# A change to a kernel

A Trainium2 kernel in raw Bass. Each change is traced through the code before it is run; then its result is given, and at the end why.

## The inputs

From the reference program:

~~~python
D_MODEL = 1024
BATCH = 1
SEQ = 256
DEPTH = 1
CHUNK = 64
DN_HEADS = 4
DN_DK = 128
DN_DV = 128
CONV_K = 4
SB_HEADS = 8
SB_DH = 64
SB_BLOCK = 128
N_EXPERTS = 16
N_GROUPS = 4
EXPERTS_PER_GROUP = N_EXPERTS // N_GROUPS
TOP_K = 2
D_FF_EXPERT = 512
LN_EPS = 1e-5
RMS_EPS = 1e-6
DEEPNORM_ALPHA = (2 * DEPTH) ** 0.25
DEEPNORM_BETA = (8 * DEPTH) ** -0.25
DN_WIDTH = DN_HEADS * DN_DK
DN_VWIDTH = DN_HEADS * DN_DV
SB_WIDTH = SB_HEADS * SB_DH
IN_WIDTHS = (DN_WIDTH, DN_WIDTH, DN_VWIDTH, DN_VWIDTH, DN_HEADS, DN_HEADS,
             SB_WIDTH, SB_WIDTH, SB_WIDTH, D_MODEL, D_MODEL)
D_IN = sum(IN_WIDTHS)
kernel_name = 'hybrid_deltanet_stickbreaking_grouped_moe'
_drawn_inputs = setup_inputs
def setup_inputs(seed: int = 0) -> dict:
    key = jax.random.key(seed)
    ks = jax.random.split(key, 20)
    f32 = jnp.float32
    def nrm(k, shape, scale):
        return jax.random.normal(k, shape, f32) * scale
    conv_ch = 2 * DN_WIDTH + DN_VWIDTH
    dt = jnp.exp(jax.random.uniform(ks[4], (DEPTH, DN_HEADS), f32, math.log(1e-3), math.log(1e-1)))
    return {
        'x': nrm(ks[0], (BATCH, SEQ, D_MODEL), 1.0),
        'w_in': nrm(ks[1], (DEPTH, D_MODEL, D_IN), D_MODEL ** -0.5),
        'conv_w': nrm(ks[2], (DEPTH, CONV_K, conv_ch), CONV_K ** -0.5),
        'dn_a_log': jnp.log(jax.random.uniform(ks[3], (DEPTH, DN_HEADS), f32, 1.0, 16.0)),
        'dn_dt_bias': dt + jnp.log(-jnp.expm1(-dt)),
        'dn_norm_w': 1.0 + nrm(ks[5], (DEPTH, DN_DV), 0.02),
        'p_a': nrm(ks[6], (DEPTH, DN_VWIDTH, D_MODEL), DN_VWIDTH ** -0.5),
        'p_b': nrm(ks[7], (DEPTH, SB_WIDTH, D_MODEL), SB_WIDTH ** -0.5),
        'w_out': nrm(ks[8], (DEPTH, D_MODEL, D_MODEL), DEEPNORM_BETA * D_MODEL ** -0.5),
        'ln1_g': 1.0 + nrm(ks[9], (DEPTH, D_MODEL), 0.02),
        'ln1_b': nrm(ks[10], (DEPTH, D_MODEL), 0.02),
        'w_router': nrm(ks[11], (D_MODEL, N_EXPERTS), D_MODEL ** -0.5),
        'router_bias': nrm(ks[12], (N_EXPERTS,), 0.01),
        'w_gate': nrm(ks[13], (DEPTH, N_EXPERTS, D_MODEL, D_FF_EXPERT), D_MODEL ** -0.5),
        'w_up': nrm(ks[14], (DEPTH, N_EXPERTS, D_MODEL, D_FF_EXPERT), D_MODEL ** -0.5),
        'w_down': nrm(ks[15], (DEPTH, N_EXPERTS, D_FF_EXPERT, D_MODEL), DEEPNORM_BETA * D_FF_EXPERT ** -0.5),
        'ln2_g': 1.0 + nrm(ks[16], (DEPTH, D_MODEL), 0.02),
        'ln2_b': nrm(ks[17], (DEPTH, D_MODEL), 0.02),
    }
def setup_inputs(seed=0):
    import zlib
    import numpy as np
    out = dict(_drawn_inputs(seed))
    spreads = {}
    factors = {'dn_norm_w': 4.445, 'ln2_g': 2.859, 'ln2_b': 2.874}
    for name, (base, spread) in spreads.items():
        noise = np.random.default_rng([zlib.crc32(name.encode()), seed]).standard_normal(out[name].shape)
        drawn = base * np.exp(spread * noise) if base else spread * noise
        out[name] = jnp.asarray(drawn.astype(out[name].dtype))
    for name, factor in factors.items():
        out[name] = (out[name] * factor).astype(out[name].dtype)
    return out
~~~

## The kernel

This version passes the check below. Parts that the changes do not touch are left out, as marked.

~~~python
from contextlib import ExitStack
import concourse.bass as bass
from concourse import mybir
import numpy as np
F32 = mybir.dt.float32
F32R = mybir.dt.float32r
I32 = mybir.dt.int32
ALU = mybir.AluOpType
ACT = mybir.ActivationFunctionType
AX_X = mybir.AxisListType.X
P = 128
D = 1024
KD = D // P
S = 256
TT = S // P
H = 4
# ... lines 17 to 19 left out
F = 512
KF = F // P
# ... lines 22 to 25 left out
NPASS_MAX = NG + 1
MASKED = -1e30
# ... lines 28 to 33 stand in the diff
NB = len(BLOCKS)
STICK_UNIT = 12
BA_COL = 2048
PB0, PA0, WO0 = 2 * NB, 2 * NB + 2, 2 * NB + 4
PRE = 2 * NB + 8
PASS = 2 * 3 * EPG
PASS_ORDER = [(0, 0), (0, 1), (1, 0), (1, 1), (0, 2), (2, 0), (2, 1), (1, 2), (3, 0), (3, 1), (2, 2), (3, 2)]
C_IDENT, C_TRIU, C_TRIL, C_ONES, C_NEG, C_LEV1 = (P * i for i in range(6))
C_LEV = C_LEV1 + P
C_SMALL = C_LEV + 7 * P
NCONST = C_SMALL + 16
# ... lines 45 to 70 left out
class Steps:
    def __init__(self, eng, sem):
        self.eng, self.sem, self.n = eng, sem, 0
    def then(self, ins):
        self.n += 1
        ins.then_inc(self.sem, 1)
        self.eng.wait_ge(self.sem, self.n)
def hybrid_moe_block(nc, consts, x, w_in, conv_w, dn_a_log, dn_dt_bias, dn_norm_w, p_a, p_b, w_out,
                     ln1_g, ln1_b, w_router, router_bias, w_gate, w_up, w_down, ln2_g, ln2_b, out):
    ctx = ExitStack()
    with ctx:
        def sem(name):
            return ctx.enter_context(nc.semaphore(name))
# ... lines 84 to 89 left out
        def place(name, shape, offset, dt=F32):
            return nc.alloc_sbuf_tensor_at(name, shape, dt, offset=offset)
        KB = 1024
        R_RAW, R_HI, R_LO = (region(NSLOT * 4 * HALF) for _ in range(3))
        R_X, R_QKV, R_CONV, R_Z = region(16 * KB), region(12 * KB), region(2 * H * (S + 4) * 4), region(4 * KB)
        R_SQ, R_SK, R_SV, R_GATE = region(4 * KB), region(4 * KB), region(4 * KB), region(16 * KB)
        R_B = [region(4 * KB) for _ in range(6)]
        R_STICK, R_CST, R_SMALL = region(9 * KB), region(NCONST * 4), region(4 * 600 + 64)
# ... lines 98 to 102 left out
        whi = place("whi", [P, NSLOT, HALF], R_HI, F32R)
        wlo = place("wlo", [P, NSLOT, HALF], R_LO, F32R)
        x0 = place("x0", [P, TT, D], R_GATE)
        xh = place("xh", [P, KD, S], R_X, F32R)
        xl = place("xl", [P, KD, S], R_X + 8 * KB, F32R)
        xres = place("xres", [P, TT, D], R_X)
# ... lines 109 to 111 left out
        raw = place("raw", [P, 2, H, S + 4], R_CONV)
# ... lines 113 to 118 left out
        LT = place("LT", [P, U, P], R_B[0])
        GB = place("GB", [P, U, P], R_B[0])
        T = place("T", [P, U, P], R_B[1])
# ... lines 122 to 127 stand in the diff
        QKT = place("QKT", [P, U, P], R_B[5])
        rn = place("rn", [P, 2 * U * P], R_B[1])
        sqq = place("sqq", [P, 2 * U * P], R_B[3])
        cwrow = place("cwrow", [P, P], R_B[3])
# ... lines 132 to 147 left out
        msum = place("msum", [P, 2, 2 * S], R_STICK + 4 * KB)
        mh = place("mh", [P, KD, S], R_GATE, F32R)
        ml = place("ml", [P, KD, S], R_GATE + 8 * KB, F32R)
        lnp = place("lnp", [P, 2, D], R_B[3])
        r2 = place("r2", [P, TT, D], R_B[0])
        SEL = place("SEL", [P, 5, TT, P], R_GATE)
        SELT = place("SELT", [P, 5, S], R_GATE + 5 * KB)
        selt_cur = place("selt_cur", [P, S], R_GATE + 10 * KB, F32R)
        spare = place("spare", [P, 512], R_SV)
        wr = place("wr", [P, KD, NE], R_SV + 2048)
        late = place("late", [P, NTABLE - NCONST], R_SV + 2560)
        xgh = place("xgh", [P, KD, P], R_QKV, F32R)
# ... lines 160 to 167 stand in the diff
        small = place("small", [P, 592], R_SMALL)
        small_i = place("small_i", [P, 8], R_SMALL + 4 * 592, I32)
        def c(at, n=P):
            return cst[:, at:at + n]
# ... lines 172 to 184 left out
        normw = cols(1)
        stats, mv, rstd = cols(4 * 6), cols(4), cols(2)
# ... lines 187 to 193 left out
        bank = [psum[:, i, :] for i in range(8)]
        def quads(t):
# ... lines 196 to 203 stand in the diff
        halves_used = sem("halves_used")
        xt_psum, xh_sb, xl_sb = sem("xt_psum"), sem("xh_sb"), sem("xl_sb")
        cw_psum, cw_sb, pads = sem("cw_psum"), sem("cw_sb"), sem("pads")
        proj_a, proj_sb = sem("proj_a"), sem("proj_sb")
        ba_psum, ba_sb = sem("ba_psum"), sem("ba_sb")
        conv_done, silu_done, sq_done = sem("conv_done"), sem("silu_done"), sem("sq_done")
        ss_psum, rn_done, qk_norm = sem("ss_psum"), sem("rn_done"), sem("qk_norm")
        gb_pre, gb_exp, g_sb = sem("gb_pre"), sem("gb_exp"), sem("g_sb")
        gc_psum, gc_sb, dif_sb, dec_exp, eg_done = (sem(n) for n in (
            "gc_psum", "gc_sb", "dif_sb", "dec_exp", "eg_done"))
        kk_psum, lq_sb, lt_psum, lt_sb, qkt_sb = (sem(n) for n in (
            "kk_psum", "lq_sb", "lt_psum", "lt_sb", "qkt_sb"))
        lev_mask, lev_y, lev_ysb, lev_p, lev_u, lev_tt, lev_t = (sem(n) for n in (
            "lev_mask", "lev_y", "lev_ysb", "lev_p", "lev_u", "lev_tt", "lev_t"))
        vk_psum, vb_sb = sem("vk_psum"), sem("vb_sb")
        u0_psum, u0_sb, s1_psum, s1_sb, ks_psum, r1_sb, qs_sb = (sem(n) for n in (
            "u0_psum", "u0_sb", "s1_psum", "s1_sb", "ks_psum", "r1_sb", "qs_sb"))
        vn_psum, vn_sb, o_psum, o_sb, osq_sb, rms_in, rms_done, on_sb = (sem(n) for n in (
            "vn_psum", "vn_sb", "o_psum", "o_sb", "osq_sb", "rms_in", "rms_done", "on_sb"))
        oat_psum, oah_sb, oal_sb = sem("oat_psum"), sem("oah_sb"), sem("oal_sb")
        z_psum, z_sb, z_masked, s_ln, s_sp, cs_psum, s_t, s_att, av_psum, obh_sb, obl_sb = (sem(n) for n in (
            "z_psum", "z_sb", "z_masked", "s_ln", "s_sp", "cs_psum", "s_t", "s_att", "av_psum", "obh_sb", "obl_sb"))
        pa_psum, pa_sb, pb_psum, msum_sb, mh_sb, ml_sb = (sem(n) for n in (
            "pa_psum", "pa_sb", "pb_psum", "msum_sb", "mh_sb", "ml_sb"))
        mix_psum, var1, rstd1, x1_sb, x1t_psum, x1t_sb = (sem(n) for n in ("mix_psum", "var1", "rstd1", "x1_sb", "x1t_psum", "x1t_sb"))
        lg_psum, aff_sb, r2_init, gsel_sb, rank_psum = (sem(n) for n in (
            "lg_psum", "aff_sb", "r2_init", "gsel_sb", "rank_psum"))
        npass_sb, sel_sb, selt_psum, selt_sb = (sem(n) for n in ("npass_sb", "sel_sb", "selt_psum", "selt_sb"))
        xg_psum, xgh_sb, xgl_sb, cur_sb, cg_sb = (sem(n) for n in ("xg_psum", "xgh_sb", "xgl_sb", "cur_sb", "cg_sb"))
        silu_sb, hid_sb, ht_psum, hth_sb, htl_sb = (sem(n) for n in ("silu_sb", "hid_sb", "ht_psum", "hth_sb", "htl_sb"))
        y_psum, yh_sb, yl_sb, sc_psum, sc_done = (sem(n) for n in ("y_psum", "yh_sb", "yl_sb", "sc_psum", "sc_done"))
        var2, rstd2, out_sb, out_done = sem("var2"), sem("rstd2"), sem("out_sb"), sem("out_done")
# ... lines 236 to 241 stand in the diff
        win_d, pa_d, pb_d, wout_d = (w.rearrange("l (k p) n -> (l p) k n", p=P) for w in (w_in, p_a, p_b, w_out))
        expert_d = [w_gate.rearrange("l e (p k) f -> (l e) p (k f)", k=KD),
                    w_up.rearrange("l e (p k) f -> (l e) p (k f)", k=KD),
                    w_down.rearrange("l e (p k) d -> (l e) p (k d)", k=KF)]
# ... lines 246 to 249 left out
        def s2(t, n):
            return t[:, n % NSLOT, :].rearrange("p (k n) -> p k n", k=2)
        def wait_split(eng, n, i=None):
            for lo_part in (lo_vector, lo_pool):
                eng.wait_ge(lo_part, (n + 1) + (0 if i is None else PASS * i))
# ... lines 255 to 261 left out
        kkb, qkb = [bank[7], bank[4]], [bank[5], bank[6]]
        block = ctx.enter_context(nc.Block())
# ... lines 264 to 270 stand in the diff
                if n < PB0:
                    a, h = BLOCKS[n // 2][0], n % 2
# ... lines 273 to 276 left out
                dst = s4(wraw, n) if n < PB0 else s2(wraw, n)
                sp.dma_start(dst, src).then_inc(raw_in[n % NSLOT], 16)
                if n == WO0:
                    sp.wait_ge(halves_used, 2 * NB)
                    for t in range(TT):
                        sp.dma_start(xres[:, t, :], x_d[t]).then_inc(xres_in, 16)
            def half_load(n, group):
                j, w = PASS_ORDER[(n - PRE) // 2]
                h = (n - PRE) % 2
                sp.dma_start(raw_half(n), expert_d[w][bass.ds(group * EPG + j, 1), :, h * HALF:(h + 1) * HALF]
                             .rearrange("e p n -> (e p) n")).then_inc(expert_in[(n - PRE) % NRAW], 16)
            def pass_loads(i, group):
                for n in range(PRE, PRE + PASS):
                    wait_split(sp, n - NRAW, i)
                    half_load(n, group)
            sp.wait_ge(halves_used, PB0 + 2)
            half_load(PRE, 0)
            sp.wait_ge(on_sb, 2)
            for n in range(PRE + 1, PRE + PASS):
                if n >= PRE + NRAW:
                    wait_split(sp, n - NRAW)
                elif n >= PRE + NSLOT:
                    wait_split(sp, WO0 + n - (PRE + NSLOT))
# ... lines 300 to 302 left out
            sp.wait_ge(npass_sb, 1)
            npass = sp.value_load(small_i[0:1, 0:1], min_val=NG, max_val=NPASS_MAX)
            with sp.Fori(NG - 1, npass) as i:
                group = sp.value_load(small_i[0:1, bass.ds(i, 1)], min_val=0, max_val=NG - 1)
# ... lines 307 to 312 stand in the diff
        def _(pe):
            mm, tr = nc.tensor.matmul, nc.tensor.transpose
            def mm3(o, wh, wl, vh, vl, start, stop):
# ... lines 316 to 330 stand in the diff
                if only != 1:
                    if u < STICK_UNIT and u >= 4:
                        pe.wait_ge(proj_sb, u - 3)
                    elif u >= STICK_UNIT:
# ... lines 335 to 341 stand in the diff
                        fl = dict(start=(k == 0), stop=(k == KD - 1))
                        if channel_major:
                            last = mm3(o[:, sub * S:(sub + 1) * S], s4(whi, n)[:, k % 4, a:a + P],
                                       s4(wlo, n)[:, k % 4, a:a + P], xh[:, k, :], xl[:, k, :], **fl)
                        else:
                            t = slice(part * P, (part + 1) * P)
                            last = mm3(o, xh[:, k, t], xl[:, k, t], s4(whi, n)[:, k % 4, :],
                                       s4(wlo, n)[:, k % 4, :], **fl)
                        final = sub == 1 or not channel_major
                        if final and part == 1 and k % 4 == 3:
                            last.then_inc(halves_used, 1)
                        elif final and part == 0 and k == KD - 1:
                            last.then_inc(proj_a, 1)
# ... lines 355 to 397 left out
            def values(g):
                pe.wait_ge(s_att, g + 1)
                for e in range(2):
                    h = 2 * g + e
                    att = stick[:, 2, e, :]
                    o = bank[2][e * DH:(e + 1) * DH, :]
# ... lines 404 to 414 stand in the diff
            pe.wait_ge(wbal_sb, 1)
            for k in range(KD):
                last = mm3(bank[4][0:8, 0:S], wbah[:, k, :], wbal[:, k, :], xh[:, k, :], xl[:, k, :],
                           start=(k == 0), stop=(k == KD - 1))
# ... lines 419 to 428 left out
            pe.wait_ge(cst_in, 16)
            for i in range(4):
                pe.wait_ge(sq_done, i // 2 + 1)
                mm(bank[4 + i], ones, sqq[:, i * 512:(i + 1) * 512], start=True, stop=True).then_inc(ss_psum, 1)
# ... lines 433 to 437 left out
            mm(bank[4][:, U:2 * U], ones, gg, start=True, stop=True).then_inc(gc_psum, 1)
# ... lines 439 to 500 left out
            project(9, 1, 1)
            level_t(5)
            level_y(6)
            project(10, 0, 0)
# ... lines 505 to 517 stand in the diff
                        if pair == 3 and sub == 1 and j % 2 == 1:
                            last.then_inc(halves_used, 1)
                if pair < 3:
# ... lines 521 to 568 left out
            def mix(t, hs, half):
                for kk in range(2):
                    k = 2 * hs + kk
                    ts, cs_ = slice(t * P, (t + 1) * P), slice(half * 512, (half + 1) * 512)
# ... lines 573 to 575 left out
            for hs in range(4):
                wait_split(pe, WO0 + hs)
                pe.wait_ge(ml_sb, hs + 1)
# ... lines 579 to 583 left out
            last.then_inc(mix_psum, 1)
            def x1k(t):
# ... lines 586 to 591 stand in the diff
                    last.then_inc(x1t_psum, 1)
            def logits(t):
                pe.wait_ge(x1t_sb, 2 * t + 2)
                for k in range(KD):
                    last = mm(bank[4 + t][0:NE, 0:P], wr[:, k, :], x1T[:, k, t * P:(t + 1) * P],
                              start=(k == 0), stop=(k == KD - 1))
                last.then_inc(lgt_psum, 1)
            x1_transposed(0)
# ... lines 600 to 611 stand in the diff
            mm(bank[5][:, 4:8], sup, gsel[:, 4:8], start=False, stop=True)
            mm(bank[5][:, 8:12], ones, gsel[:, 0:4], start=True, stop=False)
            mm(bank[5][:, 8:12], ones, gsel[:, 4:8], start=False, stop=True).then_inc(rank_psum, 1)
# ... lines 615 to 636 left out
            def expert_pass(i, last_pass):
# ... lines 638 to 649 left out
                def transposes(j):
                    pe.wait_ge(hid_sb, i * 4 + (j + 1))
                    hk = hid[:, :].rearrange("s (p k) -> s k p", k=KF)
# ... lines 653 to 659 stand in the diff
                        n = PRE + 2 * m + h
                        half_ready(n)
# ... lines 662 to 679 stand in the diff
                        last.then_inc(halves_used, 1)
                pe.wait_ge(xgl_sb, i * 2 + 2)
# ... lines 682 to 690 left out
                gate_or_up(6)
                down(7)
# ... lines 693 to 700 stand in the diff
                pe.wait_ge(cur_sb, i + 1)
# ... lines 702 to 712 stand in the diff
            expert_pass(before_last, True)
        @block.scalar
        def _(act):
# ... lines 716 to 725 stand in the diff
                    act.wait_ge(xt_psum, 2 * t + half + 1)
                    nc.scalar.copy(xh[:, 4 * half:4 * half + 4, t * P:(t + 1) * P],
                                   quads(bank[2 * t + half])).then_inc(xh_sb, 1)
            def to_hi(n, i=None):
                if n < PRE:
                    act.wait_ge(raw_in[n % NSLOT], 16 * (n // NSLOT + 1))
                else:
                    m = n - PRE
                    turns = 0 if i is None else (PASS // NRAW * 16) * i
                    act.wait_ge(expert_in[m % NRAW], turns + 16 * (m // NRAW + 1))
                if n >= NSLOT:
                    act.wait_ge(halves_used, (n - NSLOT + 1) + (0 if i is None else PASS * i))
                nc.scalar.copy(whi[:, n % NSLOT, :], raw_half(n)).then_inc(hi_done, 1)
# ... lines 739 to 769 left out
            def silu_block(blk):
# ... lines 771 to 773 left out
                if blk < 2:
# ... lines 775 to 777 left out
                    dst = sqq[:, blk * D:(blk + 1) * D].rearrange("p (a s) -> p a s", a=4)
# ... lines 779 to 896 left out
            nc.scalar.copy(U0[:, :, :], quads(bank[6])).then_inc(u0_sb, 1)
# ... lines 898 to 900 left out
            nc.scalar.copy(S1[:, :, :], quads(bank[4])).then_inc(s1_sb, 1)
# ... lines 902 to 910 left out
            to_hi(PA0)
            act.wait_ge(vn_psum, 1)
            nc.scalar.copy(VN[:, :, :], quads(bank[4])).then_inc(vn_sb, 1)
# ... lines 914 to 926 stand in the diff
            act.dma_start(late[:, :], consts[:, NCONST:NTABLE]).then_inc(late_in, 16)
            act.dma_start(wr[:, :, :], w_router.rearrange("(p k) e -> p k e", k=KD)).then_inc(wr_in, 16)
            to_hi(WO0)
            to_hi(WO0 + 1)
            for pair in range(4):
                act.wait_ge(msum_sb, pair + 1)
                nc.scalar.copy(mh[:, 2 * pair:2 * pair + 2, :],
                               msum[:, pair % 2, :].rearrange("p (a s) -> p a s", a=2)).then_inc(mh_sb, 1)
            to_hi(WO0 + 2)
            to_hi(WO0 + 3)
            act.wait_ge(wr_in, 16)
            for t in range(TT):
                for half in range(2):
                    act.wait_ge(x1t_psum, 2 * t + half + 1)
                    nc.scalar.copy(x1T[:, 4 * half:4 * half + 4, t * P:(t + 1) * P],
                                   quads(bank[2 * t + half])).then_inc(x1t_sb, 1)
                if t == 0:
                    for h in range(4):
                        to_hi(PRE + h)
# ... lines 946 to 951 stand in the diff
            def xg_hi(i):
                for half in range(2):
                    act.wait_ge(xg_psum, i * 2 + (half + 1))
                    nc.scalar.copy(xgh[:, 4 * half:4 * half + 4, :], quads(bank[7 - 7 * half])).then_inc(xgh_sb, 1)
# ... lines 956 to 961 left out
            nc.scalar.copy(cg, bank[6][:, 0:5 * EPG]).then_inc(selt_sb, 1)
            act.wait_ge(npass_sb, 1)
            before_last = act.value_load(small_i[0:1, 1:2], min_val=NG - 1, max_val=NPASS_MAX - 1)
            def expert_pass(i, last_pass):
# ... lines 966 to 968 left out
                def silu(j):
                    m = PASS_ORDER.index((j, 0))
                    act.wait_ge(halves_used, PASS * i + (PRE + 2 * (m + 1)))
                    if j >= 1:
                        act.wait_ge(hid_sb, i * 4 + j)
# ... lines 974 to 980 stand in the diff
                hid_t(0)
# ... lines 982 to 998 left out
                for o in range(2):
                    if o == 0:
                        act.wait_ge(y_psum, i + 1)
                    else:
                        act.wait_ge(halves_used, PASS * i + (PRE + PASS))
                    nc.scalar.copy(yh[:, o * 512:(o + 1) * 512], bank[5 + o]).then_inc(yh_sb, 1)
# ... lines 1005 to 1010 left out
        def _(pool):
            nc.gpsimd.memset(raw[:, :, :, 0:3], 0.0).then_inc(pads, 1)
            steps = Steps(pool, pool_steps)
            def to_lo(n, i=None):
                pool.wait_ge(hi_done, (n + 1) + (0 if i is None else PASS * i))
                s = n % NSLOT
                nc.gpsimd.tensor_tensor(wlo[:, s, LO_CUT:], raw_half(n)[:, LO_CUT:], whi[:, s, LO_CUT:].bitcast(F32),
                                        ALU.subtract).then_inc(lo_pool, 1)
            def level_mask(n):
# ... lines 1020 to 1022 left out
                nc.gpsimd.tensor_tensor(CM[:, :, :], LT[:, :, :], m, ALU.mult).then_inc(lev_mask, 1)
            for n in range(15):
                to_lo(n)
            pool.wait_ge(cst_in, 16)
# ... lines 1027 to 1041 left out
            for t in range(TT):
                pool.wait_ge(rms_in, t + 1)
                hs_ = slice(t * H, (t + 1) * H)
                nc.gpsimd.tensor_tensor(rms[:, hs_], ssq[:, hs_], c(C_SMALL + 1, H), ALU.pow).then_inc(rms_done, 1)
# ... lines 1046 to 1056 stand in the diff
            def expert_pass(i, last_pass):
                pool.wait_ge(halves_used, PASS * i + (PRE + 1))
                nc.gpsimd.tensor_copy(selt_cur[:, :], SELT[:, bass.ds(i, 1), :].rearrange("p n s -> p (n s)")).then_inc(cur_sb, 1)
                for n in range(PRE + NSLOT, PRE + PASS + (0 if last_pass else NSLOT)):
                    to_lo(n, i)
# ... lines 1062 to 1070 stand in the diff
            steps = Steps(dve, dve_steps)
            def to_lo(n, i=None):
                dve.wait_ge(hi_done, (n + 1) + (0 if i is None else PASS * i))
                s = n % NSLOT
                v.tensor_tensor(wlo[:, s, 0:LO_CUT], raw_half(n)[:, 0:LO_CUT], whi[:, s, 0:LO_CUT].bitcast(F32), ALU.subtract).then_inc(lo_vector, 1)
# ... lines 1076 to 1078 left out
            def u_update(n):
                for half in range(2):
                    dve.wait_ge(lev_p, 2 * (n - 1) + half + 1)
                    us = UT[:, 4 * half:4 * half + 4, :]
                    v.tensor_tensor(us, us, quads(bank[5 + 2 * half]), ALU.subtract).then_inc(lev_u, 1)
# ... lines 1084 to 1088 left out
            def mask_scores(g):
                dve.wait_ge(z_sb, g + 1)
                diag = stick[:, 0, :, :].rearrange("p e (b s) -> p e b s", s=P)[:, :, 0:3:2, :]
                v.tensor_tensor(diag, diag, neg.unsqueeze(1).unsqueeze(1).to_broadcast([P, 2, 2, P]),
                                ALU.add).then_inc(z_masked, 1)
            def softplus(g):
                dve.wait_ge(z_masked, g + 1)
                dve.wait_ge(s_ln, g + 1)
                v.scalar_tensor_tensor(stick[:, 1, :, :], stick[:, 0, :, :], 0.0, stick[:, 1, :, :],
                                       ALU.max, ALU.add).then_inc(s_sp, 1)
            def exponents(g):
                dve.wait_ge(cs_psum, g + 1)
                if g >= 1:
                    dve.wait_ge(av_psum, g)
                v.tensor_tensor(stick[:, 2, :, :], stick[:, 0, :, :], psum[:, 2:4, 0:384], ALU.subtract).then_inc(s_t, 1)
# ... lines 1104 to 1109 stand in the diff
                    ks, ts = slice(4 * half, 4 * half + 4), slice(t * P, (t + 1) * P)
                    v.tensor_tensor(xl[:, ks, ts], quads(bank[2 * t + half]), xh[:, ks, ts].bitcast(F32),
                                    ALU.subtract).then_inc(xl_sb, 1)
            block_lo(0)
            block_lo(1)
            dve.wait_ge(small_in, 16 * 5)
            dve.wait_ge(wbah_sb, 1)
            v.tensor_tensor(wbal[:, :, :], wba, wbah[:, :, :].bitcast(F32), ALU.subtract).then_inc(wbal_sb, 1)
# ... lines 1118 to 1120 left out
            dve.wait_ge(pads, 1)
            def conv(blk):
                dve.wait_ge(proj_sb, 2 * blk + 2)
                for k in range(CONV_K):
                    for h in range(H):
                        j = 4 * blk + h
                        src, dst = raw[:, blk % 2, h, k:k + S], qkvT[:, j, :]
# ... lines 1128 to 1130 left out
                        else:
                            ins = v.scalar_tensor_tensor(dst, src, w, dst, ALU.mult, ALU.add)
# ... lines 1133 to 1175 left out
            for u in range(U):
                ins = v.scalar_tensor_tensor(L[:, u, :], quad(kkb[u // 4], u % 4),
# ... lines 1178 to 1180 left out
            for t in range(TT):
                ins = v.tensor_tensor(QKT[:, 4 * t:4 * t + 4, :], quads(qkb[t]), DEC[:, 4 * t:4 * t + 4, :], ALU.mult)
# ... lines 1183 to 1230 left out
            def output_norm(t):
# ... lines 1232 to 1234 left out
                v.tensor_scalar(ssq[:, hs_], ssq[:, hs_], 1.0 / P, RMS_EPS, ALU.mult, ALU.add).then_inc(rms_in, 1)
            def norm_gate(t):
# ... lines 1237 to 1239 left out
                for u in range(t * H, (t + 1) * H):
                    ins = v.scalar_tensor_tensor(ON[:, u, :], O[:, u, :], rms[:, u:u + 1],
# ... lines 1242 to 1244 left out
            v.tensor_copy(O[:, 0:H, :], quads(bank[5])).then_inc(o_sb, 1)
# ... lines 1246 to 1248 left out
            for h in range(H):
                ins = v.scalar_tensor_tensor(R1[:, h, :], quad(bank[6], h), nbg[:, H + h:H + h + 1],
# ... lines 1251 to 1261 stand in the diff
                v.scalar_tensor_tensor(oal[:, :, ts], quads(bank[5 + 2 * t]), normw, oah[:, :, ts].bitcast(F32),
# ... lines 1263 to 1270 stand in the diff
            dve.wait_ge(gates_sb, 1)
            for pair in range(4):
                if pair < 3:
                    dve.wait_ge(pb_psum, pair + 1)
                else:
                    dve.wait_ge(halves_used, PB0 + 2)
                ins = v.tensor_tensor(gp[4 + pair], gp[4 + pair], bank2(pair), ALU.mult)
            steps.then(ins)
# ... lines 1279 to 1295 stand in the diff
            def half_stats(src, t, half):
                v.bn_stats(st[:, t, half, :], src[:, half * 512:(half + 1) * 512]).then_inc(bn_sem, 1)
            def norm_stats(t, count, done):
                dve.wait_ge(bn_sem, count)
# ... lines 1300 to 1312 stand in the diff
                        dve.wait_ge(halves_used, PRE)
                    xs = xres[:, t, half * 512:(half + 1) * 512]
                    steps.then(v.scalar_tensor_tensor(xs, xs, ALPHA, bank[2 * t + half], ALU.mult, ALU.add))
                    half_stats(xres[:, t, :], t, half)
                norm_stats(t, 2 * t + 2, var1)
# ... lines 1318 to 1324 stand in the diff
            v.tensor_copy(aff, bank[6][:, 0:TT * NE])
            sel3 = selv.rearrange("p (t e) -> p t e", t=TT)
            steps.then(v.tensor_tensor(sel3, bank[6][:, 0:TT * NE].rearrange("p (t e) -> p t e", t=TT),
                                       rbias.unsqueeze(1).to_broadcast([P, TT, NE]), ALU.add))
            def rank_of_four(dst, src, n, limit):
# ... lines 1330 to 1338 left out
                steps.then(v.tensor_reduce(dst, gt.rearrange("p (q j) -> p q j", j=4), AX_X, ALU.add))
                steps.then(v.tensor_single_scalar(dst, dst, limit, ALU.is_lt))
            rank_of_four(top2, selv, 2 * NG, 2.0)
            steps.then(v.tensor_tensor(selv, selv, top2, ALU.mult))
# ... lines 1343 to 1348 stand in the diff
            c5 = comb5.rearrange("p (t n j) -> p t n j", t=TT, n=5)
            v.tensor_copy(s5[:, :, 0:NG], gsel.rearrange("p (t g) -> p t g", t=TT))
# ... lines 1351 to 1387 left out
            def xg_lo(i):
                for half in range(2):
                    dve.wait_ge(xgh_sb, i * 2 + (half + 1))
                    ks = slice(4 * half, 4 * half + 4)
                    v.tensor_tensor(xgl[:, ks, :], quads(bank[7 - 7 * half]), xgh[:, ks, :].bitcast(F32),
                                    ALU.subtract).then_inc(xgl_sb, 1)
# ... lines 1394 to 1398 left out
            def expert_pass(i, last_pass):
# ... lines 1400 to 1402 left out
                def hidden(j):
                    m = PASS_ORDER.index((j, 1))
                    dve.wait_ge(halves_used, PASS * i + (PRE + 2 * (m + 1)))
# ... lines 1406 to 1408 left out
                    v.scalar_tensor_tensor(hid[:, :], silu_g[:, :], cgcur[:, j:j + 1],
# ... lines 1410 to 1416 stand in the diff
                dve.wait_ge(cg_sb, i + 1)
# ... lines 1418 to 1437 left out
                for o in range(2):
                    dve.wait_ge(yh_sb, i * 2 + (o + 1))
                    os_ = slice(o * 512, (o + 1) * 512)
                    v.tensor_tensor(yl[:, os_], bank[5 + o], yh[:, os_].bitcast(F32), ALU.subtract).then_inc(yl_sb, 1)
# ... lines 1442 to 1479 left out
~~~

## The check

Each version is built for the chip and then run in the instruction-level simulator with its race detector on. The run must end, and the outputs must be finite and agree with the reference within bounds. A version can fail by a data race, a semaphore race, a deadlock, NaN or inf, wrong values, a read of memory that it has not written, or a refusal by the build. The simulator fills memory that was never written with NaN and refuses most reads of bytes that still belong to an earlier tile. The race detector takes semaphore waits and drains, with what follows from them, as order. Queue order serves between TensorE's matmuls and transposes, except in the row-tile case below; on another engine it does not order a compute instruction's write after an earlier compute instruction's read, whatever the distance. It also counts as data races, when nothing orders them, two engines on one PSUM bank and 32-partition quadrant, reads included; two matmuls from different row tiles of one tiling mode into one bank and quadrant; and two Pool instructions in which different Q7 cores both read or both write the same 16 partitions, the cores being counted from each operand's start partition. A wait on an engine's compute instruction covers its earlier compute instructions. Most reads of SBUF or PSUM bytes last written under another tensor's name are refused, padding included.

## Change 1, to the kernel above

~~~diff
--- before.py
+++ after.py
@@ -28,6 +28,7 @@
 HALF = 2048
 NSLOT = 4
 NRAW = 8
+NORM_CUT = 704
 LO_CUT = 1536
 BLOCKS = [(0, "qkv"), (512, "qkv"), (1024, "qkv"), (2056, "sq"), (2568, "sk"), (3080, "sv"), (1536, "z"),
           (3592, "gate"), (4104, "gate"), (4616, "gate"), (5128, "gate")]
@@ -122,6 +123,7 @@
         UT = place("UT", [P, U, P], R_B[2])
         Y = place("Y", [P, U, P], R_B[3])
         CM = place("CM", [P, U, P], R_B[4])
+        idle = place("idle", [P, 512], R_B[4], mybir.dt.bfloat16)
         wbah = place("wbah", [P, KD, 8], R_B[5], F32R)
         wbal = place("wbal", [P, KD, 8], R_B[5] + 256, F32R)
         baT = place("baT", [P, S], R_B[5] + KB)
@@ -160,8 +162,8 @@
         xgl = place("xgl", [P, KD, P], R_QKV + 4 * KB, F32R)
         hid = place("hid", [P, F], R_B[2])
         silu_g = place("silu_g", [P, F], R_B[2] + 2 * KB)
-        hth = place("hth", [P, KF, P], R_GATE + 11 * KB, F32R)
-        htl = place("htl", [P, KF, P], R_GATE + 13 * KB, F32R)
+        hth = [place(f"hth{i}", [P, KF, P], (R_GATE + 11 * KB, R_STICK + 4 * KB)[i], F32R) for i in range(2)]
+        htl = [place(f"htl{i}", [P, KF, P], (R_GATE + 13 * KB, R_STICK + 6 * KB)[i], F32R) for i in range(2)]
         yh = place("yh", [P, D], R_X + 8 * KB, F32R)
         yl = place("yl", [P, D], R_X + 12 * KB, F32R)
         cst = place("cst", [P, NCONST], R_CST)
@@ -196,8 +198,9 @@
             return t.rearrange("p (k s) -> p k s", s=P)
         def quad(t, j):
             return t[:, j * P:(j + 1) * P]
-        (ident_in, x_in, cst_in, small_in, ln1_in, ln2_in, wr_in, late_in, xres_in) = (sem(n) for n in (
-            "ident_in", "x_in", "cst_in", "small_in", "ln1_in", "ln2_in", "wr_in", "late_in", "xres_in"))
+        x_in = [sem(f"x_in{t}") for t in range(TT)]
+        (ident_in, cst_in, small_in, ln1_in, ln2_in, wr_in, late_in, xres_in) = (sem(n) for n in (
+            "ident_in", "cst_in", "small_in", "ln1_in", "ln2_in", "wr_in", "late_in", "xres_in"))
         raw_in = [sem(f"raw_in{i}") for i in range(NSLOT)]
         expert_in = [sem(f"expert_in{i}") for i in range(NRAW)]
         hi_done, lo_vector, lo_pool = sem("hi_done"), sem("lo_vector"), sem("lo_pool")
@@ -236,6 +239,8 @@
         bn_sem = sem("bn_sem")
         dve_steps, act_steps, pool_steps = sem("dve_steps"), sem("act_steps"), sem("pool_steps")
         wbah_sb, wbal_sb, lgt_psum, lgt_sb = sem("wbah_sb"), sem("wbal_sb"), sem("lgt_psum"), sem("lgt_sb")
+        table_in = sem("table_in")
+        idle_set, x1_pool, out_pool = sem("idle_set"), sem("x1_pool"), sem("out_pool")
         zg_silu, gates_sb = sem("zg_silu"), sem("gates_sb")
         x_d = x.rearrange("b (t p) d -> (b t) p d", p=P)
         out_d = out.rearrange("b (t p) d -> (b t) p d", p=P)
@@ -264,7 +269,7 @@
         @block.sync
         def _(sp):
             for t in range(TT):
-                sp.dma_start(x0[:, t, :], x_d[t]).then_inc(x_in, 16)
+                sp.dma_start(x0[:, t, :], x_d[t]).then_inc(x_in[t], 16)
             for n in range(PRE):
                 if n >= NSLOT:
                     wait_split(sp, n - NSLOT)
@@ -307,6 +312,7 @@
                 pass_loads(i, group)
             for t in range(TT):
                 sp.wait_ge(out_sb, t + 1)
+                sp.wait_ge(out_pool, t + 1)
                 sp.dma_start(out_d[t], r2[:, t, :]).then_inc(out_done, 16)
             sp.wait_ge(out_done, 16 * TT)
         @block.tensor
@@ -316,15 +322,21 @@
                 mm(o, wh, vh, start=start, stop=False)
                 mm(o, wh, vl, start=False, stop=False)
                 return mm(o, wl, vh, start=False, stop=stop)
+            def keep_clock(n, weights, moving, b):
+                for _ in range(n):
+                    mm(b[:, 0:moving.free_size()], weights, moving, start=True, stop=True)
+            pe.wait_ge(idle_set, 1)
+            keep_clock(9, idle[:, 0:P], idle[:, :], bank[7])
             pe.wait_ge(ident_in, 16)
-            pe.wait_ge(x_in, 16 * TT)
             for t in range(TT):
+                pe.wait_ge(x_in[t], 16)
                 for half in range(2):
                     for k in range(4):
                         last = tr(quad(bank[2 * t + half], k), quad(x0[:, t, :], 4 * half + k), ident)
                     last.then_inc(xt_psum, 1)
+            keep_clock(20, idle[:, 0:P], idle[:, :], bank[7])
             pe.wait_ge(xl_sb, 4)
-            def project(b, part, only=None):
+            def project(b, part, only=None, ks=range(KD)):
                 u = 2 * b + part
                 o = bank[unit_bank(u)]
                 channel_major = BLOCKS[b][1] not in ("sv", "z")
@@ -335,7 +347,7 @@
                         pe.wait_ge(proj_sb, u - 1)
                 for sub in range(2 if channel_major else 1) if only is None else (only,):
                     a = (2 * part + sub) * P
-                    for k in range(KD):
+                    for k in ks:
                         n = 2 * b + k // 4
                         if k % 4 == 0 and part == 0 and sub == 0:
                             wait_split(pe, n)
@@ -404,11 +416,14 @@
                     mm(o[:, 0:S], sv[:, 0, h * DH:(h + 1) * DH], att[:, 0:S], start=True, stop=False)
                     last = mm(o[:, P:S], sv[:, 1, h * DH:(h + 1) * DH], att[:, S:S + P], start=False, stop=True)
                 last.then_inc(av_psum, 1)
-            project(0, 0)
+            for ks in (range(4), range(4, KD)):
+                for part in range(2):
+                    project(0, part, 0, ks)
+            project(0, 0, 1)
             pe.wait_ge(small_in, 16 * 5)
             nrow = CONV_K * 3 * H
             tr(bank[4][:, 0:nrow], cwrow[0:nrow, :], cst[0:nrow, C_IDENT:C_IDENT + nrow]).then_inc(cw_psum, 1)
-            project(0, 1)
+            project(0, 1, 1)
             project(1, 0)
             project(1, 1)
             pe.wait_ge(cw_sb, 1)
@@ -505,13 +520,12 @@
             level_p(6)
             project(10, 0, 1)
             def project_branch(n0, bh, bl, first_bank, pair, psum_sem):
-                if pair == 0:
-                    wait_split(pe, n0)
-                    wait_split(pe, n0 + 1)
                 for sub in range(2):
                     a = (2 * pair + sub) * P
                     for j in range(4):
                         n = n0 + j // 2
+                        if pair == 0 and sub == 0 and j % 2 == 0:
+                            wait_split(pe, n)
                         last = mm3(bank[first_bank + pair][:, sub * S:(sub + 1) * S],
                                    s2(whi, n)[:, j % 2, a:a + P], s2(wlo, n)[:, j % 2, a:a + P],
                                    bh[:, j, :], bl[:, j, :], start=(j == 0), stop=(j == 3))
@@ -586,6 +600,7 @@
                 return xres[:, t, :].rearrange("s (p k) -> s k p", k=KD)
             def x1_transposed(t):
                 pe.wait_ge(x1_sb, t + 1)
+                pe.wait_ge(x1_pool, t + 1)
                 for half in range(2):
                     for k in range(4):
                         last = tr(quad(bank[2 * t + half], k), x1k(t)[:, 4 * half + k, :], ident)
@@ -600,12 +615,16 @@
             for hs in range(4):
                 mix(1, hs, 1).then_inc(halves_used, 1)
             logits(0)
+            clock = dict(weights=mh[:, 6, 0:P], moving=mh[:, 6:8, :].rearrange("p k s -> p (k s)"), b=bank[7])
+            keep_clock(6, **clock)
             x1_transposed(1)
+            keep_clock(2, **clock)
             logits(1)
             for t in range(TT):
                 pe.wait_ge(lgt_sb, t + 1)
                 last = tr(bank[6][:, t * NE:(t + 1) * NE], lgt[0:NE, t * P:(t + 1) * P], cst[0:NE, C_IDENT:C_IDENT + NE])
             last.then_inc(lg_psum, 1)
+            keep_clock(16, **clock)
             pe.wait_ge(gsel_sb, 1)
             mm(bank[5][:, 0:4], sup, gsel[:, 0:4], start=True, stop=True)
             mm(bank[5][:, 4:8], ones, gsel[:, 0:4], start=True, stop=False)
@@ -653,7 +672,7 @@
                     for k in range(KF):
                         last = tr(quad(bank[4], k), hk[:, k, :], ident)
                     last.then_inc(ht_psum, 1)
-                def down(m):
+                def down(m, between=None):
                     j = PASS_ORDER[m][0]
                     pe.wait_ge(htl_sb, i * 4 + (j + 1))
                     for h in range(2):
@@ -662,18 +681,21 @@
                         for o in range(2):
                             for kk in range(2):
                                 k = 2 * h + kk
-                                last = mm3(bank[5 + o], hth[:, k, :], htl[:, k, :], s2(whi, n)[:, kk, o * 512:(o + 1) * 512],
+                                last = mm3(bank[5 + o], hth[j % 2][:, k, :], htl[j % 2][:, k, :], s2(whi, n)[:, kk, o * 512:(o + 1) * 512],
                                            s2(wlo, n)[:, kk, o * 512:(o + 1) * 512], start=(j == 0 and k == 0), stop=False)
                         last.then_inc(halves_used, 1)
+                        if h == 0 and between is not None:
+                            transposes(between)
                 def last_down(m):
-                    pe.wait_ge(htl_sb, i * 4 + 4)
+                    j = PASS_ORDER[m][0]
+                    pe.wait_ge(htl_sb, i * 4 + (j + 1))
                     for h in range(2):
                         n = PRE + 2 * m + h
                         half_ready(n)
                         for o in range(2):
                             for kk in range(2):
                                 k = 2 * h + kk
-                                last = mm3(bank[5 + o], hth[:, k, :], htl[:, k, :], s2(whi, n)[:, kk, o * 512:(o + 1) * 512],
+                                last = mm3(bank[5 + o], hth[j % 2][:, k, :], htl[j % 2][:, k, :], s2(whi, n)[:, kk, o * 512:(o + 1) * 512],
                                            s2(wlo, n)[:, kk, o * 512:(o + 1) * 512], start=False, stop=(k == KF - 1))
                             if h == 1 and o == 0:
                                 last.then_inc(y_psum, 1)
@@ -693,8 +715,7 @@
                 gate_or_up(8)
                 transposes(2)
                 gate_or_up(9)
-                down(10)
-                transposes(3)
+                down(10, between=3)
                 if not last_pass:
                     gather(i + 1)
                 last_down(11)
@@ -702,11 +723,15 @@
                 if not last_pass:
                     pe.wait_ge(xgl_sb, i * 2 + 4)
                 for o in range(2):
+                    os_ = slice(o * 512, (o + 1) * 512)
+                    places = [(bank[[7, 4, 5, 6][2 * o + t]], slice(t * P, (t + 1) * P)) for t in range(TT)]
+                    pe.wait_ge(yh_sb, i * 2 + (o + 1))
+                    if o == 1:
+                        pe.wait_ge(yl_sb, i * 2 + 2)
+                    for b, ts in places:
+                        mm(b, selt_cur[:, ts], yh[:, os_], start=True, stop=False)
                     pe.wait_ge(yl_sb, i * 2 + (o + 1))
-                    for t in range(TT):
-                        b = bank[[7, 4, 5, 6][2 * o + t]]
-                        ts, os_ = slice(t * P, (t + 1) * P), slice(o * 512, (o + 1) * 512)
-                        mm(b, selt_cur[:, ts], yh[:, os_], start=True, stop=False)
+                    for b, ts in places:
                         mm(b, selt_cur[:, ts], yl[:, os_], start=False, stop=True).then_inc(sc_psum, 1)
             with pe.Fori(0, before_last) as i:
                 expert_pass(i, False)
@@ -716,10 +741,13 @@
             steps = Steps(act, act_steps)
             a_ = nc.scalar.activation
             act.dma_start(cst[:, 0:P], consts[:, 0:P]).then_inc(ident_in, 16)
+            act.wait_ge(pads, 1)
+            nc.scalar.copy(normw, raw[:, 0, 0, 0:1]).then_inc(table_in, 1)
             act.dma_start(cwrow[0:CONV_K * 3 * H, :], conv_w.rearrange("l k (j c) -> (l k j) c", c=P)).then_inc(small_in, 16)
             act.dma_start(wba, win_d[:, :, BA_COL:BA_COL + 8]).then_inc(small_in, 16)
             act.dma_start(alog, row(dn_a_log)).then_inc(small_in, 16)
             act.dma_start(dtb, row(dn_dt_bias)).then_inc(small_in, 16)
+            act.wait_ge(table_in, 1)
             act.dma_start(normw, dn_norm_w.rearrange("l (p o) -> (l p) o", o=1)).then_inc(small_in, 16)
             for t in range(TT):
                 for half in range(2):
@@ -914,13 +942,13 @@
             act.wait_ge(proj_sb, 2 * NB)
             a_(gates[:, KD:2 * KD, :], gates[:, KD:2 * KD, :], ACT.Sigmoid).then_inc(gates_sb, 1)
             output_squares(1)
+            to_hi(PA0 + 1)
             def branch_a_hi(t):
                 act.wait_ge(oat_psum, t + 1)
                 nc.scalar.mul(oah[:, :, t * P:(t + 1) * P], quads(bank[5 + 2 * t]), normw).then_inc(oah_sb, 1)
             branch_a_hi(0)
-            to_hi(PA0 + 1)
+            branch_a_hi(1)
             a_(gates[:, 0:KD, :], gates[:, 0:KD, :], ACT.Sigmoid).then_inc(gates_sb, 1)
-            branch_a_hi(1)
             act.dma_start(lnp[:, 0, :], row(ln1_g)).then_inc(ln1_in, 16)
             act.dma_start(lnp[:, 1, :], row(ln1_b)).then_inc(ln1_in, 16)
             act.dma_start(rbias, router_bias.partition_broadcast(P)).then_inc(late_in, 16)
@@ -946,6 +974,7 @@
                 act.wait_ge(lgt_psum, t + 1)
                 a_(lgt[0:NE, t * P:(t + 1) * P], bank[4 + t][0:NE, 0:P], ACT.Sigmoid).then_inc(lgt_sb, 1)
             act.wait_ge(x1_sb, 2)
+            act.wait_ge(x1_pool, 2)
             act.dma_start(lnp[:, 0, :], row(ln2_g)).then_inc(ln2_in, 16)
             act.dma_start(lnp[:, 1, :], row(ln2_b)).then_inc(ln2_in, 16)
             nc.scalar.mul(r2[:, :, :], xres[:, :, :], ALPHA).then_inc(r2_init, 1)
@@ -974,7 +1003,7 @@
                     a_(silu_g[:, :], bank[2 * (j % 2)], ACT.Silu).then_inc(silu_sb, 1)
                 def hid_t(j):
                     act.wait_ge(ht_psum, i * 4 + (j + 1))
-                    nc.scalar.copy(hth[:, :, :], quads(bank[4])).then_inc(hth_sb, 1)
+                    nc.scalar.copy(hth[j % 2][:, :, :], quads(bank[4])).then_inc(hth_sb, 1)
                 matrix_hi(2)
                 silu(0)
                 matrix_hi(3)
@@ -1046,11 +1075,21 @@
                 to_lo(PA0 + t)
             for n in range(WO0, WO0 + 4):
                 to_lo(n)
-            for t in range(TT):
-                pool.wait_ge(var1, t + 1)
-                nc.gpsimd.tensor_tensor(rstd[:, t:t + 1], rstd[:, t:t + 1], c(C_SMALL + 1, 1), ALU.pow).then_inc(rstd1, 1)
-                for h in range(2):
-                    to_lo(PRE + 2 * t + h)
+            def normalise(dst, t, var, ready, done):
+                mine = slice(NORM_CUT, D)
+                pool.wait_ge(var, t + 1)
+                nc.gpsimd.tensor_tensor(rstd[:, t:t + 1], rstd[:, t:t + 1], c(C_SMALL + 1, 1), ALU.pow).then_inc(ready, 1)
+                steps.then(nc.gpsimd.scalar_tensor_tensor(dst[:, mine], dst[:, mine], mv[:, 2 * t:2 * t + 1],
+                                                          lnp[:, 0, mine], ALU.subtract, ALU.mult))
+                pool.wait_ge(ready, t + 1)
+                nc.gpsimd.scalar_tensor_tensor(dst[:, mine], dst[:, mine], rstd[:, t:t + 1], lnp[:, 1, mine],
+                                               ALU.mult, ALU.add).then_inc(done, 1)
+            pool.wait_ge(ln1_in, 32)
+            normalise(xres[:, 0, :], 0, var1, rstd1, x1_pool)
+            to_lo(PRE)
+            normalise(xres[:, 1, :], 1, var1, rstd1, x1_pool)
+            for h in range(1, 4):
+                to_lo(PRE + h)
             pool.wait_ge(npass_sb, 1)
             before_last = pool.value_load(small_i[0:1, 1:2], min_val=NG - 1, max_val=NPASS_MAX - 1)
             pool.wait_ge(selt_sb, 1)
@@ -1062,9 +1101,9 @@
             with pool.Fori(0, before_last) as i:
                 expert_pass(i, False)
             expert_pass(before_last, True)
+            pool.wait_ge(ln2_in, 32)
             for t in range(TT):
-                pool.wait_ge(var2, t + 1)
-                nc.gpsimd.tensor_tensor(rstd[:, t:t + 1], rstd[:, t:t + 1], c(C_SMALL + 1, 1), ALU.pow).then_inc(rstd2, 1)
+                normalise(r2[:, t, :], t, var2, rstd2, out_pool)
         @block.vector
         def _(dve):
             v = nc.vector
@@ -1104,6 +1143,7 @@
             def branch_b(g):
                 dve.wait_ge(obh_sb, g + 1)
                 v.tensor_tensor(obl[:, g, :], bank[2][:, 0:S], obh[:, g, :].bitcast(F32), ALU.subtract).then_inc(obl_sb, 1)
+            v.memset(idle[:, :], 0.0).then_inc(idle_set, 1)
             for t in range(TT):
                 for half in range(2):
                     dve.wait_ge(xh_sb, 2 * t + half + 1)
@@ -1251,11 +1291,11 @@
                                              VB[:, H + h, :], ALU.mult, ALU.add)
             ins.then_inc(r1_sb, 1)
             norm_gate(0)
+            to_lo(PA0)
             dve.wait_ge(o_psum, 2)
             dve.wait_ge(qs_sb, 1)
             v.tensor_tensor(O[:, H:U, :], QS[:, :, :], quads(bank[6]), ALU.add).then_inc(o_sb, 1)
             output_norm(1)
-            to_lo(PA0)
             def branch_a_lo(t):
                 dve.wait_ge(oah_sb, t + 1)
                 ts = slice(t * P, (t + 1) * P)
@@ -1263,8 +1303,8 @@
                                        ALU.mult, ALU.subtract).then_inc(oal_sb, 1)
             norm_gate(1)
             branch_a_lo(0)
+            branch_a_lo(1)
             to_lo(PA0 + 1)
-            branch_a_lo(1)
             gp = [gates[:, 2 * q:2 * q + 2, :] for q in range(8)]
             def bank2(b):
                 return bank[b].rearrange("p (a s) -> p a s", a=2)
@@ -1279,17 +1319,24 @@
             dve.wait_ge(gates_sb, 2)
             to_lo(WO0)
             to_lo(WO0 + 1)
-            for pair in range(4):
+            def merged(pair):
+                return msum[:, pair % 2, :].rearrange("p (a s) -> p a s", a=2)
+            def merge(pair):
                 if pair < 3:
                     dve.wait_ge(pa_psum, pair + 1)
                 else:
                     dve.wait_ge(halves_used, PA0 + 2)
-                m = msum[:, pair % 2, :].rearrange("p (a s) -> p a s", a=2)
                 steps.then(v.tensor_tensor(gp[pair], gp[pair], bank2(4 + pair), ALU.mult))
-                v.tensor_tensor(m, gp[pair], gp[4 + pair], ALU.add).then_inc(msum_sb, 1)
+                v.tensor_tensor(merged(pair), gp[pair], gp[4 + pair], ALU.add).then_inc(msum_sb, 1)
+            def merged_lo(pair):
                 dve.wait_ge(mh_sb, pair + 1)
                 ps = slice(2 * pair, 2 * pair + 2)
-                v.tensor_tensor(ml[:, ps, :], m, mh[:, ps, :].bitcast(F32), ALU.subtract).then_inc(ml_sb, 1)
+                v.tensor_tensor(ml[:, ps, :], merged(pair), mh[:, ps, :].bitcast(F32), ALU.subtract).then_inc(ml_sb, 1)
+            merge(0)
+            for pair in range(1, 4):
+                merge(pair)
+                merged_lo(pair - 1)
+            merged_lo(3)
             to_lo(WO0 + 2)
             to_lo(WO0 + 3)
             st = stats.rearrange("p (t h s) -> p t h s", t=TT, h=2)
@@ -1300,13 +1347,18 @@
                 steps.then(v.bn_aggr(mv[:, 2 * t:2 * t + 2], st[:, t, :, :].rearrange("p h s -> p (h s)")))
                 v.tensor_scalar_add(rstd[:, t:t + 1], mv[:, 2 * t + 1:2 * t + 2], LN_EPS).then_inc(done, 1)
             def normalise(dst, t, ready, done):
-                steps.then(v.scalar_tensor_tensor(dst, dst, mv[:, 2 * t:2 * t + 1], lnp[:, 0, :], ALU.subtract, ALU.mult))
+                mine = slice(0, NORM_CUT)
+                steps.then(v.scalar_tensor_tensor(dst[:, mine], dst[:, mine], mv[:, 2 * t:2 * t + 1], lnp[:, 0, mine],
+                                                  ALU.subtract, ALU.mult))
                 dve.wait_ge(ready, t + 1)
-                v.scalar_tensor_tensor(dst, dst, rstd[:, t:t + 1], lnp[:, 1, :], ALU.mult, ALU.add).then_inc(done, 1)
+                v.scalar_tensor_tensor(dst[:, mine], dst[:, mine], rstd[:, t:t + 1], lnp[:, 1, mine],
+                                       ALU.mult, ALU.add).then_inc(done, 1)
             dve.wait_ge(xres_in, 16 * TT)
             dve.wait_ge(ln1_in, 32)
             def mix_norm(t):
                 for half in range(2):
+                    if t == 1 and half == 1:
+                        to_lo(PRE)
                     if half == 0:
                         dve.wait_ge(mix_psum, t + 1)
                     elif t == 1:
@@ -1318,7 +1370,7 @@
                 normalise(xres[:, t, :], t, rstd1, x1_sb)
             mix_norm(0)
             mix_norm(1)
-            for h in range(4):
+            for h in range(1, 3):
                 to_lo(PRE + h)
             dve.wait_ge(lg_psum, 1)
             dve.wait_ge(late_in, 32)
@@ -1343,6 +1395,7 @@
             steps.then(v.tensor_reduce(gscore, selv.rearrange("p (g i) -> p g i", i=EPG), AX_X, ALU.add))
             rank_of_four(gsel, gscore, TT, 1.0)
             v.sem_inc(gsel_sb, 1)
+            to_lo(PRE + 3)
             t3 = top2.rearrange("p (g i) -> p g i", i=EPG)
             s5 = sel5.rearrange("p (t n) -> p t n", t=TT)
             r5 = rank5.rearrange("p (t n) -> p t n", t=TT)
@@ -1410,7 +1463,8 @@
                                            bank[2 * (j % 2) + 1], ALU.mult, ALU.mult).then_inc(hid_sb, 1)
                 def hid_t(j):
                     dve.wait_ge(hth_sb, i * 4 + (j + 1))
-                    v.tensor_tensor(htl[:, :, :], quads(bank[4]), hth[:, :, :].bitcast(F32), ALU.subtract).then_inc(htl_sb, 1)
+                    v.tensor_tensor(htl[j % 2][:, :, :], quads(bank[4]), hth[j % 2][:, :, :].bitcast(F32),
+                                    ALU.subtract).then_inc(htl_sb, 1)
                 v.tensor_copy(cgcur, cg.rearrange("p (n j) -> p n j", j=EPG)[:, bass.ds(i, 1), :]
                               .rearrange("p n j -> p (n j)")).then_inc(cg_sb, 1)
                 matrix_lo(2)
~~~

### Trace

1. Inventory, in the diff's order.
- `NORM_CUT = 704`; `idle`, bf16 [P,512], 1 KiB at `R_B[4]`.
- `hth`, `htl` become pairs; the second copies lie at `R_STICK` + 4 and + 6 KiB, 2 KiB each.
- `x_in` becomes one semaphore per tile; `table_in`, `idle_set`, `x1_pool`, `out_pool` are new.
- SP: one `x_in[t]` per load; the output waits for `out_pool` too.
- PE: `keep_clock` into `bank[7]`; `project` takes `ks` and block 0 is reordered; `project_branch` waits per half; x1 waits for `x1_pool`; `transposes(3)` goes inside `down(10)`; the scatter is reordered.
- ACT: an early copy into `normw`; `to_hi(PA0 + 1)` and `branch_a_hi(1)` earlier; an `x1_pool` wait; `hth[j % 2]`.
- Pool: columns 704 to 1023 of both norms; `to_lo` moved around.
- DVE: `idle` memset; `to_lo(PA0)` earlier; merge pipelined; columns 0 to 703 of the norms; `to_lo(PRE..PRE+3)` spread out.

2. `idle`. Who writes it before PE reads, and who takes the bytes next? `v.memset(idle[:, :], 0.0)` increments `idle_set`, and PE waits for 1, so all 512 columns are written. `sqq` is 8 KiB at `R_B[3]`, so its second half covers `R_B[4]`. ACT writes that half in `silu_block(1)`, on projections that PE issues after both `keep_clock` calls. PE finishes matmuls in order, so those reads are over. CM and `lnp` come later still. Both operands are bf16, and 512 fp32 outputs are exactly one bank.

3. `bank[7]` at the start: the tile transposes use banks 2t+half, 0 to 3. The next printed writer of 7 is PE, `mm(bank[4 + i], ones, ...)` with `start=True`. `unit_bank` is not printed, but all of its writes come from PE too.

4. `normw`. ACT waits `pads`, so column 0 of `raw` has been written by Pool's memset of columns 0:3. The copy increments `table_in`, ACT waits for it, and only then starts the DMA into `normw`. Write after write is ordered, and `small_in` still reaches 80.

5. Block 0. Do `proj_a` and `halves_used` keep their counts? Sub 0 with k 0..3: part 0 waits for half 0, part 1 follows. With k 4..7, part 0 waits for half 1. `final` is false for sub 0, so nothing increments. `project(0, 0, 1)` gives `proj_a` one at k=7; `project(0, 1, 1)` gives `halves_used` two, at k=3 and k=7. Totals match the former ones. Two accumulation groups are open at once, units 0 and 1. A clear by `first_mm` hurts only in a shared bank, as the Trainium skill's PSUM page states. The `proj_sb` waits begin at u = 4, which points to four banks in rotation, though `unit_bank` is left out. Within one bank, sub 1 starts only after sub 0's sum is complete.

6. Branch A. PA0 is 24 and PA0+1 is 25. `to_hi(25)` wants `halves_used >= 22`; ACT has just waited `proj_sb >= 2 * NB`, so the block projections are past and no cycle arises from moving it before `branch_a_hi(0)`. DVE `to_lo(24)` needs `hi_done` 25, given by `to_hi(PA0)`, issued before ACT's VN copy. `lo_vector` still counts 24 then 25. In `project_branch`, j=0 waits for n0 and j=2 for n0+1, before the first use of each.

7. Merge. The order is merge 0, 1, lo 0, merge 2, lo 1, merge 3, lo 2, lo 3, over two `msum` slots. merge(2) rewrites slot 0. ACT's read is covered since lo(0) waited `mh_sb >= 1`. DVE's own read in lo(0) precedes a write on the same engine, which queue order does not settle. The `steps.then` on `gp[2]` inside merge(2) increments after lo(0) and is waited for, and a wait on that instruction covers the earlier lo(0). merge(3) against lo(1) goes the same way. `gates`' placement is left out. If mh and ml overlie it, lo(0) writes at most the bytes of `gp[4]`, which merge(0) has already read; `mh_sb` establishes that.

8. `clock` reads `mh[:, 6:8]`, bytes 6 to 8 KiB of `R_GATE`. SEL covers 0 to 5 KiB, so early SEL writes miss them. SELT covers 5 to 10 KiB, but it is filled from PE's transposes (`selt_psum`), issued after `keep_clock(16)`. PE waited `ml_sb` up to 4, so mh is complete. DVE's last read of bank 7, in merge(3), precedes that `ml_sb`.

9. LayerNorm split. Can Pool rewrite columns 704 to 1023 while DVE still reads them for statistics? `norm_stats` waits `bn_sem`, steps `bn_aggr`, and only the last write increments `var1`; Pool waits `var1`. DVE then touches 0:704 only. Pool's two in-place steps are parted by `steps.then`, and its `rstd` read by the wait on `ready`. All operands are SBUF and start at partition 0. The Trainium skill does not say whether the Pool engine takes `scalar_tensor_tensor`; that remains a small risk. Readers: PE waits `x1_sb` and `x1_pool`; ACT waits both for 2 before refilling `lnp` and making r2. Pool waits `ln1_in` and `ln2_in`; SP waits `out_sb` and `out_pool`. LN2's reuse of `mv` follows `x1_pool` through PE to `lg_psum` and DVE.

10. Does `to_lo(PRE)` inside `mix_norm(1)` stall? It wants ACT's `to_hi(PRE)`: x1 transposes of tile 0 and `halves_used >= WO0 + 1`. The first needs `mix_norm(0)` and Pool's tile 0, both done or independent. The second comes from `mix(1, hs, 1)`, issued right after `x1_transposed(0)`. Pool's `to_lo(PRE)` precedes its tile 1 and has the same needs. No cycle. DVE's order PRE, +1, +2, +3 keeps the count truthful.

11. Experts. `hth[0]` serves j = 0 and 2, `hth[1]` j = 1 and 3. `transposes(3)` now falls between the halves of `down(10)`, which reads `hth[0]`; `hid_t(3)` writes `hth[1]`, last read by `down(7)`, before `transposes(2)`. Bank 4 is free because `down(10)` waited `htl_sb` for i*4+3. hidden(3) needs `halves_used` PRE+20, complete after `gate_or_up(9)`. A cycle would need DVE or ACT to convert matrix 12 before hidden(3), since its second half waits for PRE+22. Those lines are left out; matrix 11 needs only PRE+20. The next pass's `hid_t(0)` follows `down(10)`. `msum` in `R_STICK` was finished long before.

12. Scatter. For o=0 the targets are banks 7 and 4: bank 4 was released by `htl_sb` i*4+4, bank 7 by `xgl_sb` in a pass that gathers. PE reads `yh` half 0 after `yh_sb`, without touching bank 5, which DVE may still be reading. For o=1 the targets are 5 and 6, and `pe.wait_ge(yl_sb, i * 2 + 2)` places both readers of both banks before the first start. Each bank has one open group.

13. Weighing. No printed line leaves an unordered access or an unmet wait. The riskiest new access is Pool's in-place write of `xres[:, 704:]`, closed by `pool.wait_ge(var, t + 1)` ahead and `pe.wait_ge(x1_pool, t + 1)` behind. What remains is the unseen conversion order around hidden(3) and the Pool operation's legality. The forecast is a pass.

Verdict before the run: it passes the check (chance of passing: 83 in 100).

### Result

The version was refused by the build.

~~~text
ValueError: I-4216: Engine Pool is invalid for TensorScalarPtr instruction. Must be DVE. A scalar_tensor_tensor runs only on the Vector engine (DVE), and the compiler refuses the program. Use nc.vector.scalar_tensor_tensor
  line 1531, in kernel: hybrid_moe_block(nc, *args)
  line 1039, in hybrid_moe_block: @block.gpsimd
  line 1088, in _: normalise(xres[:, 0, :], 0, var1, rstd1, x1_pool)
  line 1082, in normalise: steps.then(nc.gpsimd.scalar_tensor_tensor(dst[:, mine], dst[:, mine], mv[:, 2 * t:2 * t + 1],
~~~

## Trying a fix

Step 9 named this risk: the build refuses `I-4216`, a `scalar_tensor_tensor` on Pool, at the first call in `normalise`. The second call there is the same slip. Pool already runs `tensor_tensor`, so columns 704 to 1023 need four of them, with mean and `rstd` broadcast and a wait between each.

~~~diff
--- before.py
+++ after.py
@@ -1080,9 +1080,12 @@
                 pool.wait_ge(var, t + 1)
                 nc.gpsimd.tensor_tensor(rstd[:, t:t + 1], rstd[:, t:t + 1], c(C_SMALL + 1, 1), ALU.pow).then_inc(ready, 1)
-                steps.then(nc.gpsimd.scalar_tensor_tensor(dst[:, mine], dst[:, mine], mv[:, 2 * t:2 * t + 1],
-                                                          lnp[:, 0, mine], ALU.subtract, ALU.mult))
+                wide = [P, D - NORM_CUT]
+                steps.then(nc.gpsimd.tensor_tensor(dst[:, mine], dst[:, mine],
+                                                   mv[:, 2 * t:2 * t + 1].to_broadcast(wide), ALU.subtract))
+                steps.then(nc.gpsimd.tensor_tensor(dst[:, mine], dst[:, mine], lnp[:, 0, mine], ALU.mult))
                 pool.wait_ge(ready, t + 1)
-                nc.gpsimd.scalar_tensor_tensor(dst[:, mine], dst[:, mine], rstd[:, t:t + 1], lnp[:, 1, mine],
-                                               ALU.mult, ALU.add).then_inc(done, 1)
+                steps.then(nc.gpsimd.tensor_tensor(dst[:, mine], dst[:, mine],
+                                                   rstd[:, t:t + 1].to_broadcast(wide), ALU.mult))
+                nc.gpsimd.tensor_tensor(dst[:, mine], dst[:, mine], lnp[:, 1, mine], ALU.add).then_inc(done, 1)
             pool.wait_ge(ln1_in, 32)
             normalise(xres[:, 0, :], 0, var1, rstd1, x1_pool)
~~~

Subtract mean, multiply by gain, multiply by `rstd`, add bias is the same formula in the same order. The three `steps.then` waits part the in-place writes, and `done` still rises once per tile, so `x1_pool` and `out_pool` keep their counts. New risks are the broadcast of a one-column operand and the vector block, which the refused build had not reached. The simulator may also show a race that the refusal hid. A pass is likelier. Chance of passing: 82 in 100.

The patched version passed the check.

The message names the first of the two Pool calls, and its rule covers the second; with both replaced, nothing behind them fails the check; the patched version was not run on a chip. The patch cures the fault. It keeps the split at `NORM_CUT` and the formula, but Pool now issues four operations over its columns for each tile in place of two, with a wait after each of the first three. No other printed Pool line needs mending.

## Why change 1 failed

The rule comes from the build's message: a `scalar_tensor_tensor` runs only on the Vector engine, whatever its operands, shapes and semaphores. Before the change both steps of each norm were issued on `v` over all columns, and Pool gave only the `rstd` power, as a `tensor_tensor`. The new Pool helper `normalise` took over the Vector engine's form along with its columns.

On a chip. The build refuses this version, so no program exists and nothing reaches a chip.

The trace in hindsight. Step 9 went wrong in its weighing. It reached the right line, left open whether Pool takes `scalar_tensor_tensor`, and filed that as "a small risk"; step 13 named it again and still forecast a pass. An operand check (SBUF, partition 0) stood in for a check of the operation itself.

The printed code gave a hint, not proof. Every `scalar_tensor_tensor` shown before the change, as in `softplus`, `conv`, `norm_gate` and the old `normalise`, is issued on `v`, while Pool's printed compute is `memset`, `tensor_copy` and `tensor_tensor`. The operation was therefore new to Pool among the printed lines, and deserved much more than a small risk.

The patched version passed with all the rest of the change in place, so the order traced in step 9, with `var1` ahead of Pool's writes and `x1_pool` behind them, held.

To carry over. When a change moves work from the Vector engine to another engine, check that the new engine accepts each instruction, not only its operands and order: a `scalar_tensor_tensor` runs only on the Vector engine.
